# A change to a kernel

A Trainium2 kernel in raw Bass. Each change is traced through the code before it is run; then its result is given, and at the end why.

## The inputs

From the reference program:

~~~python
D_MODEL = 1024
BATCH = 1
SEQ = 256
DEPTH = 2
FOURIER_WIDTH = D_MODEL // 2
FOURIER_GROUPS = 4
CONV_WIDTH = D_MODEL // 2
CONV_KERNEL = 31
HEAD_DIM = 64
N_Q_HEADS = D_MODEL // HEAD_DIM
N_KV_HEADS = N_Q_HEADS // 4
WINDOW = 128
BLOCK = 128
ROPE_THETA = 10000.0
N_EXPERTS = 16
EXPERT_FF = D_MODEL
CAPACITY_FACTOR = 2
EPS = 1e-6
N_EVEN = (DEPTH + 1) // 2
N_ODD = DEPTH // 2
F32 = jnp.float32
D_FF = 2816
Q_BLOCK = 128
N_BRANCH = 3
SB_HEADS = 8
SB_HD = 64
MLA_HEADS = 8
MLA_NOPE = 64
MLA_ROPE = 32
MLA_V = 64
MLA_Q_LORA = 256
MLA_KV_LORA = 128
NSA_HEADS = 8
NSA_GROUPS = 2
NSA_REP = NSA_HEADS // NSA_GROUPS
NSA_HD = 64
CMP_LEN = 32
CMP_STRIDE = 16
CMP_HIDDEN = 128
SLC_LEN = 64
SLC_TOPK = 16
SLC_Q_CHUNK = 64
WIN = 512
FORCE_SCORE = 1e3
NEG_INF = -1e30
SB_W = SB_HEADS * SB_HD
NSA_KV_W = NSA_GROUPS * NSA_HD
N_IN = sum(IN_SIZES)
_drawn_inputs = setup_inputs
def setup_inputs(seed=0):
    out = dict(first_inputs(seed))
    for name, value in second_inputs(seed + 1).items():
        if name != "x":
            out[name + "_2"] = value
    return out
def setup_inputs(seed=0):
    import zlib
    import numpy as np
    out = dict(_drawn_inputs(seed))
    spreads = {}
    factors = {'mix_norm_g': 7.908,
     'ffn_norm_g': 4.654,
     'conv_b': 5.565,
     'conv_ln_g': 8.0,
     'conv_ln_b': 8.0,
     'attn_sink': 8.0,
     'router_b': 8.0,
     'mla_q_norm_2': 8.0,
     'mla_kv_norm_2': 5.108,
     'mla_qk_gain_q_2': 8.0,
     'mla_qk_gain_k_2': 8.0,
     'nsa_q_gain_2': 8.0,
     'nsa_k_gain_2': 8.0}
    for name, (base, spread) in spreads.items():
        noise = np.random.default_rng([zlib.crc32(name.encode()), seed]).standard_normal(out[name].shape)
        drawn = base * np.exp(spread * noise) if base else spread * noise
        out[name] = __import__('jax').numpy.asarray(drawn.astype(out[name].dtype))
    for name, factor in factors.items():
        out[name] = (out[name] * factor).astype(out[name].dtype)
    return out
~~~

## The kernel

This version passes the check below. Parts that the changes do not touch are left out, as marked.

~~~python
import itertools
import math
import numpy as np
import concourse.bass as bass
from concourse import mybir
from concourse.alu_op_type import AluOpType as ALU
F32 = mybir.dt.float32
I32 = mybir.dt.int32
F32R = mybir.dt.float32r
ACT = mybir.ActivationFunctionType
AX = mybir.AxisListType
P = 128
S = 256
TT = S // P
# ... lines 15 to 28 left out
HD = 64
# ... lines 30 to 33 left out
N_SLOT = 14
LENT = 6
SPLIT = 4
FILLS, FILL_W = 16, 256
# ... lines 38 to 42 left out
STEPS_A = (1, 1, 2)
STEPS_B = (1, 1, 1)
STEPS_C, SPACED, NSA_AFTER = 1, 2, 4
class Event:
    def __init__(self, nc, name, keys):
        self.name, self.sem, self.n = name, nc.alloc_semaphore("s_" + name), 0
        self.place = {key if type(key) is tuple else (key,): i + 1 for i, key in enumerate(keys)}
    def at(self, *key):
        key = key[0] if len(key) == 1 and type(key[0]) is tuple else key
        return self.sem, self.place[key]
    def inc(self, *key):
        key = key[0] if len(key) == 1 and type(key[0]) is tuple else key
        self.n += 1
        assert self.place[key] == self.n, (self.name, key, self.place[key], self.n)
        return self.sem, 1
class Line:
    def __init__(self, nc, name):
        self.sem, self.n, self.now = nc.alloc_semaphore("s_own_" + name), 0, None
    def own(self):
        self.n += 1
        self.now = (self.sem, self.n)
        return self.sem, 1
    def ev(self, event, *key):
        step = event.inc(*key)
        self.now = event.at(*key)
        return step
def keys(*dims):
    return list(itertools.product(*[range(d) if type(d) is int else d for d in dims]))
def run(steps):
    for _ in steps:
        pass
def spaced(steps, n):
    while True:
        for _ in range(n - 1):
            yield
        next(steps, None)
        yield
def weave(background, steps, *streams):
    streams = list(streams)
    while streams:
        for st in list(streams):
            for _ in range(st[1]):
                if next(st[0], streams) is streams:
                    streams.remove(st)
                    break
            for _ in range(steps):
                next(background, None)
# ... lines 90 to 96 left out
def constants():
# ... lines 98 to 123 left out
    cos, sin = _rope(np.arange(S), 32)
    c["cos64"], c["sin64"] = _tiles(cos), _tiles(sin)
    cos, sin = _rope(np.arange(S), 16)
    c["cos32"], c["sin32"] = _tiles(cos), _tiles(sin)
    ends = np.arange(16) * 16 + 31
    cos, sin = _rope(ends, 32)
# ... lines 130 to 150 left out
    out, at = {}, 0
# ... lines 152 to 185 left out
def pack_spectrum():
# ... lines 187 to 191 left out
    def cos(a, b):
        return np.cos(w * (a[:, None] * b[None, :] % CONV_N))
    def sin(a, b):
# ... lines 195 to 204 left out
def build(nc, A, consts, n_col, n_row):
    T, V, C, G, Y = nc.tensor, nc.vector, nc.scalar, nc.gpsimd, nc.sync
# ... lines 207 to 221 left out
    stat = sb("stat", 64)
    off, at = {}, 0
# ... lines 224 to 251 left out
    def K(name):
        a, n = off[name]
        return const_sb[:, a:a + n]
# ... lines 255 to 257 left out
    def row(name, a=0, n=None):
        o, full = row_off[name]
        return row_sb[:, o + a:o + a + (n or full - a)]
# ... lines 261 to 266 left out
        def __init__(self, plain, rounded, size, at=0):
# ... lines 268 to 282 left out
    def wide(ap, n):
        return ap.unsqueeze(1).broadcast_to([ap.shape[0], n, ap.shape[1]])
    def deep(ap, n):
        return ap.unsqueeze(2).broadcast_to([ap.shape[0], ap.shape[1], n])
# ... lines 287 to 316 left out
    at_.ang, at_.r, at_.cos, at_.sin = r.take(TT, 32), r.take(TT, 32), r.take(TT, 32), r.take(TT, 32)
# ... lines 318 to 321 left out
    at_.bufs = [(r.take(4, S), r.take(2, 4, P), r.take(32)) for _ in range(2)]
# ... lines 323 to 328 left out
    at_.t1, at_.t2 = r.take(8, 32), r.take(8, 32)
# ... lines 330 to 354 left out
    mx = Space()
# ... lines 356 to 358 left out
    mx.hT_high, mx.hT_low = hT_r, own_r[:, split_at, :].rearrange("p (k s) -> p k s", k=KT)
    mx.fill_high = [own_r[:, split_at + 1 + n, :] for n in range(2)]
    a, r = arena_from(0), lent_from(0)
    mx.oT = a.take(3, 4, S)
    mark_o = a.top
    mx.nq, mx.kv = a.take(TT, 512), a.take(TT, 512)
    mx.mla_sums, mx.mla_r, mx.nsa_sums = a.take(TT, 8), a.take(TT, 8), a.take(TT * 12)
    mx.kr_sums, mx.kr = a.take(TT), a.take(TT, 32)
    mx.vm = a.take(TT, 8, HD)
    mark_mla = a.top
    mx.mqT, mx.mkT = a.take(8, S), a.take(8, S)
    mx.k_squares = mx.mkT[:, 0:4, :].rearrange("p a s -> p (a s)").rearrange("p (t h d) -> p t h d", t=TT, h=8)
    mark_prep = a.top
    mx.merge, mx.low = r.take(3, TT, D), r.take(TT, 416)
    mx.ckT, mx.cvT = r.take(S), r.take(S)
    mx.gates = r.take(TT, 24)
    mark_sb = r.top
    mx.sqT, mx.skT, mx.sv = r.take(4, S), r.take(4, S), r.take(TT, 512)
    mx.z, mx.sp = r.take(2, 3 * P), r.take(2, 3 * P)
    mx.cT, mx.qm, mx.km = a.take(3, S), a.take(TT, 768), a.take(TT, 8, 96)
    mx.mt1, mx.mt2 = a.take(TT, 8, 16), a.take(TT, 8, 16)
    mx.kv5 = mx.kv.rearrange("p t (a b c) -> p t a b c", a=2, b=2)
    r = lent_from(mark_sb)
    mx.bufs = [(r.take(4, S), r.take(2, 4, P), r.take(32)) for _ in range(2)]
    a = arena_from(mark_prep)
    mx.qT, mx.kT = a.take(4, S), a.take(4, S)
    mark_nsa = a.top
    e = Room(early_f, None, EARLY)
    mx.TB, mx.hsb, mx.hTs = e.take(32, 2, 16), e.take(P), e.take(2, 32)
    mx.kc, mx.vc, mx.kcT = e.take(HD), e.take(HD), e.take(32)
    mx.ct1, mx.ct2, mx.rr = e.take(32), e.take(32), e.take(HD)
    nsa_slot = ring_sb[:, N_SLOT - LENT - 1, :]
    mx.qn = nsa_slot[:, 0:TT * 512].rearrange("p (t c) -> p t c", t=TT)
    mx.kd = nsa_slot[:, TT * 512:].rearrange("p (t a b d) -> p t a b d", t=TT, a=4, b=2)
    mx.nt1, mx.nt2 = rope_sb[:, 0], rope_sb[:, 1]
    a = arena_from(mark_nsa)
    mx.E, mx.pT = a.take(8, 32), a.take(8, P)
    a, r = arena_from(mark_o), lent_from(3 * TT * D)
    mx.y, mx.prod = a.take(TT, D), a.take(2, 512)
    a = arena_from(mark_mla)
    cut_bufs[("mo", 0)] = cut_bufs[("mo", 1)] = [(a.take(SLOT, rounded=True), a.take(SLOT, rounded=True)) for _ in range(2)]
    mx.oT_high, mx.oT_low = r.take(3, 4, S, rounded=True), r.take(3, 4, S, rounded=True)
    r = lent_from(3 * TT * D)
    mx.yT_high, mx.yT_low = r.take(KT, S, rounded=True), r.take(KT, S, rounded=True)
    class E:
        pass
    E.inputs, E.cols_in = nc.alloc_semaphore("s_inputs"), nc.alloc_semaphore("s_cols_in")
    E.late_in, E.bias_in = nc.alloc_semaphore("s_late_in"), nc.alloc_semaphore("s_bias_in")
    E.router_in = [nc.alloc_semaphore(f"s_router_in{n}") for n in range(2)]
    E.ident_in, E.x_in = nc.alloc_semaphore("s_ident_in"), nc.alloc_semaphore("s_x_in")
    E.cond_a = Event(nc, "cond_silu", keys(1))
    E.cond_v = Event(nc, "cond", ["zero", 0])
    E.mod_slice = Event(nc, "mod_products", keys(4, 12))
    E.mod_part = Event(nc, "mod_parts", keys(4))
    E.gate_part = Event(nc, "gate_parts", (0, 1, 3))
    E.ahead_part = Event(nc, "ahead_gate_part", keys(1))
    E.mod_cols = Event(nc, "mod_columns", [(m, c) for m in range(4) for c in range(2 if m == 2 else 1)])
    E.mod_biased = Event(nc, "mod_biased", [(m, c) for m in range(4) for c in range(2 if m == 2 else 1)])
    E.mod_gate = Event(nc, "mod_gate", [(m, n) for m in (0, 1, 3) for n in range(2)])
    E.gate_out = Event(nc, "gate_rows", [(m, n) for m in (0, 1, 2, 3) for n in range(2)])
    E.spread_v, E.spread_p = Event(nc, "spread_wide", keys(1)), Event(nc, "spread_products", keys(1))
    split_shift, split_gain, routed = (0, 2), (5, 6, 7, 8, 9, 10), (1, 3)
    E.x_new = Event(nc, "x_new", keys(11, (0, "half", 1)))
    E.norm_act = Event(nc, "norm_act", keys(11, ("sqrt0", "x0", "sqrt1", "x1")))
    E.norm_r0 = Event(nc, "norm_r0", keys(11))
    E.norm_dve = Event(nc, "norm_dve", keys(11, ("tail", "r1", "x1")))
    E.hT_pe = Event(nc, "hT_turned", [(u, k) for u in range(11) if u != 4 for k in range(KT)])
    E.hT_act = Event(nc, "hT_act", [(u, k) for u in range(4) for k in range(KT) if k % 2])
    E.hT_high = Event(nc, "hT_high", [(u, k) for u in range(11) if u in split_shift + split_gain for k in range(KT)])
    E.hT_dve = Event(nc, "hT_dve", [(u, k) for u in range(11) if u != 4 for k in range(KT) if u not in routed or k % 2 == 0])
    E.gained = Event(nc, "gained", keys(4))
    E.hT_sum = Event(nc, "hT_sum", [(u, k) for u in split_shift for k in range(0, KT, 2)])
# ... lines 431 to 433 left out
    E.cut_high, E.cut_low = Event(nc, "cut_high", pieces), Event(nc, "cut_low", pieces)
    final = {(st, c, n - 1) for st, c, n in stages if st != "mi"} | {("mo", c, p) for c in range(2) for p in (1, 3, 5)}
    products = {"fc": 6, "at": 6, "ff": FT, "mi": 9, "mo": 0}
    E.cut_used = Event(nc, "cut_multiplied", [(st, c, p) for st, c, n in stages for p in range(products[st], n)
                                              if (st, c, p) not in final])
    E.rows = Event(nc, "rows_product", [(st, c, p, b) for st, c, n in stages for p in range(n) if (st, c, p) in final
                                        for b in range(4)])
    E.fc_pe = Event(nc, "fc_pe", ["gate0", "gate1", "value0", "value1", "taps", ("f", 0), ("f", 1), "ahead", ("f", 2), ("f", 3), *[("back", j) for j in range(4)],
                                    "mean"] + [("ch", g) for g in range(4)] + ["var"] + [("seq", g) for g in range(4)])
    E.fc_act = Event(nc, "fc_act", [("sig", n) for n in range(TT)] + ["w", "wx"] + [("uf", n) for n in range(4)] +
                     [("conv", n) for n in range(4)] + [("mid", g) for g in range(4)] + [("std", 0)] + [("yf", g) for g in range(4)] +
                     [(s, n) for n in range(4) for s in ("silu", "yc")])
# ... lines 446 to 490 left out
    E.fill = Event(nc, "fill", keys(2, FILLS))
    E.filled = Event(nc, "filled", keys(2, FILLS))
# ... lines 493 to 503 left out
                                         [("k", n) for n in range(4)] + ["q", "k_var"] + [("qT", h) for h in range(0, 8, 2)] +
                                         ["k"] + [("kT", h) for h in range(0, 8, 2)]))
# ... lines 506 to 515 stand in the diff
    E.cs_dve = Event(nc, "cmp_probs", keys(2, TT, ("sub", "p", "pT", "o")))
    E.o_high, E.o_low = Event(nc, "o_high", keys(2, 3)), Event(nc, "o_low", keys(2, 3))
    E.opened = Event(nc, "opened", keys(2, 3))
    E.merged = Event(nc, "merged", keys(2, 3, 4))
    E.yT_pe = Event(nc, "yT_turned", keys(2, KT))
# ... lines 521 to 527 stand in the diff
        if st == "fc" and p < 6:
            return E.fc_pe.at(["gate0", "gate1", "value0", "value1", ("f", 1), ("f", 3)][p])
        if st == "at" and p < 6:
# ... lines 531 to 540 left out
    def rounded_slot(slot):
        return own_r[:, next(n for n in range(split_at) if slot_of[n] is slot), :]
# ... lines 543 to 564 left out
    def sync_program():
        own, lent = [*range(N_SLOT - LENT), N_SLOT], list(range(N_SLOT - LENT, N_SLOT))
        order, landed, owner = list(own), [0] * (N_SLOT + 1), [None] * (N_SLOT + 1)
        extra = [split_at + 1, split_at + 2, split_at + 3]
        def load(name, freed, *pieces):
# ... lines 570 to 577 left out
            got[name] = (slot_of[n], slot_sem[n], landed[n])
# ... lines 579 to 715 left out
    def tensor_program():
# ... lines 717 to 1051 left out
        def attention(units, base, score_banks=((0, 1), (2, 3)), turn_banks=(4, 5), out_bank=6, bufs=None, late=None, after=None):
# ... lines 1053 to 1101 left out
        def windowed():
# ... lines 1103 to 1128 left out
            T.wait_ge(*E.at_dve.at(("rope", 1)))
# ... lines 1130 to 1137 left out
            def other_queries():
                for _ in range(LATE_STEPS):
                    next(mod)
                T.wait_ge(*E.at_dve.at(("rope", 2)))
# ... lines 1142 to 1174 left out
        def stick_breaking(l, fill, first_fills):
# ... lines 1176 to 1223 left out
        def mla_prepare(l, fill):
# ... lines 1225 to 1255 left out
            for v, dst, ready in ((mx.qm, "qT", "q"), (mx.km.rearrange("p t h d -> p t (h d)"), "kT", "k")):
                yield
                T.wait_ge(*E.ml_dve.at(l, ready))
                v4 = v.rearrange("p t (h d) -> p t h d", d=96)
# ... lines 1260 to 1268 left out
        def compress(l):
            yield
            for c in range(2):
                T.wait_ge(*E.cm_dve.at(l, ("TB", c)))
                for part in range(2):
                    slot, *landed = got["cmp1", l, c, part]
                    T.wait_ge(*landed)
                    for n in range(16):
                        ii, j = part * 16 + n, n % 4
                        i = mm(psum[32 * j:32 * j + 32, 6, 0:P], mx.TB[:, ii].rearrange("p g n -> p (g n)"),
                               slot[:, n * P:(n + 1) * P], ii < 4, ii >= 28, tile_position=(0, 32 * j))
                    i.then_inc(*E.cm_pe.inc(l, (f"h{part}", c)))
                yield
                T.wait_ge(*E.cm_act.at(l, ("hsb", c)))
                mm(psum[:, 7, c * 32:(c + 1) * 32], mx.hsb, K("stack"), True, True).then_inc(*E.cm_pe.inc(l, ("turn", c)))
            yield
            slot, *landed = got["uq", l]
            T.wait_ge(*landed)
            T.wait_ge(*E.cm_act.at(l, ("gelu", 1)))
            for c in range(2):
                at = 1536 + c * HD
                i = mm(psum[0:32, 7, (1 + c) * HD:(2 + c) * HD], mx.hTs[:, c, :], slot[:, at:at + HD], True, True)
            i.then_inc(*E.cm_pe.inc(l, "out"))
            yield
# ... lines 1293 to 1299 stand in the diff
                for t in range(TT):
                    src = mx.qn[:, t, k * P:(k + 1) * P] if k < 4 else mx.kd[:, t, k - 4].rearrange("p a d -> p (a d)")
# ... lines 1302 to 1308 stand in the diff
            T.wait_ge(*E.ns_act.at(l, ("T", 7)))
            T.wait_ge(*E.cm_dve.at(l, "kcT"))
            for t in range(TT):
                if t:
                    T.wait_ge(*E.cs_dve.at(l, t - 1, "pT"))
                for h in range(8):
                    o = 64 * (h % 2)
                    i = mm(psum[:, 4 + h % 2, (h // 2) * 32:(h // 2 + 1) * 32], mx.qT[o:o + 64, h // 2, t * P:(t + 1) * P],
                           mx.kcT[o:o + 64, :], True, True)
                i.then_inc(*E.cs_pe.inc(l, t, "s"))
                yield
                if t:
                    T.wait_ge(*E.cs_dve.at(l, t - 1, "o"))
                next(fill, None)
                T.wait_ge(*E.cs_dve.at(l, t, "p"))
                for h in range(8):
                    i = tp(psum[0:32, 4 + h // 4, (h % 4) * P:(h % 4 + 1) * P], mx.E[:, (h % 2) * 4 + h // 2, :])
                i.then_inc(*E.cs_pe.inc(l, t, "turn"))
                yield
                next(fill, None)
                T.wait_ge(*E.cs_dve.at(l, t, "pT"))
                for h in range(8):
                    o = 64 * (h % 2)
                    i = mm(psum[o:o + 64, 6, (h // 2) * P:(h // 2 + 1) * P], mx.vc[0:32, :], mx.pT[0:32, h, :], True, True)
                i.then_inc(*E.cs_pe.inc(l, t, "o"))
                yield
        def mixer(l):
# ... lines 1336 to 1366 left out
            T.wait_ge(*E.cm_dve.at(l, "out"))
# ... lines 1368 to 1370 left out
            def fillers():
                for n in range(FILLS):
                    w = (mx.fill_high[n % 2], rounded_slot(got["fill", l, n][0]))
                    if n:
                        T.wait_ge(*E.filled.at(l, n - 1))
                    T.wait_ge(*E.fill_low.at(l, n))
                    for t in range(TT):
                        tok = slice(t * P, (t + 1) * P)
                        for k in range(KT):
                            i = mm3(psum[:, 7, t * FILL_W:(t + 1) * FILL_W], (high[:, k, tok], low[:, k, tok]),
                                    tuple(v[:, k * FILL_W:(k + 1) * FILL_W] for v in w), k == 0, k == KT - 1)
                            if k == 3 or (k == 7 and t == 0):
                                yield
                    i.then_inc(*E.fill.inc(l, n))
                    filled[0] += 1
                    yield
            def nsa_all():
                yield from nsa_prepare(l, fill)
                yield from compressed(l, fill)
            fill = fillers()
            mla = mla_prepare(l, fill)
# ... lines 1392 to 1404 left out
            for br in range(3):
# ... lines 1406 to 1411 left out
                if br == 1:
                    T.wait_ge(*E.filled.at(l, FILLS - 1))
# ... lines 1414 to 1448 left out
    mla_units = [dict(
# ... lines 1450 to 1452 left out
    nsa_units = [dict(
# ... lines 1454 to 1459 left out
    def scalar_program():
        def af(out, a, f, **kw):
            return C.activation(out, a, f, **kw)
        def cut(st, c, p, half=None, freed=None):
# ... lines 1464 to 1471 left out
            af(parts(st, c, p)[0][:, part], slot[:, part], ACT.Copy).then_inc(
# ... lines 1473 to 1508 left out
        def normalise(u):
# ... lines 1510 to 1514 left out
            def squares(t, cols, at):
# ... lines 1516 to 1662 left out
        def attention(units, base, score_banks=((0, 1), (2, 3)), turn_banks=(4, 5), out_bank=6, bufs=None, late=None, after=None):
# ... lines 1664 to 1697 left out
        def windowed():
# ... lines 1699 to 1721 left out
            def after(n):
# ... lines 1723 to 1754 left out
        def stick_breaking(l, fill, nsa_squares):
            for n in range(4):
                C.wait_ge(*E.sb_pe.at(l, "z", n))
                if n:
                    C.wait_ge(*E.sb_pe.at(l, "suffix", n - 1))
                af(mx.sp, psum[:, 0:2, 0:3 * P], ACT.Softplus).then_inc(*act.ev(E.sb_z, l, n))
                C.preload_act_table(ACT.Exp)
                yield
                next(fill, None)
                yield
                if n == 2:
                    nsa_squares()
                C.wait_ge(*E.sb_add.at(l, n))
                af(mx.z, mx.z, ACT.Exp).then_inc(*act.ev(E.sb_w, l, n))
                if n == 2:
                    C.wait_ge(*E.ns_dve.at(l, "var"))
                    af(mx.nsa_sums, mx.nsa_sums, ACT.Sqrt).then_inc(*act.ev(E.ns_act, l, "sqrt"))
                if n < 3:
                    C.preload_act_table(ACT.Softplus)
                next(fill, None)
                yield
        def mla_prepare(l, fill):
# ... lines 1777 to 1783 left out
            C.wait_ge(*E.cm_dve.at(l, "var"))
            af(stat[0:32, 0:1], stat[0:32, 0:1], ACT.Sqrt).then_inc(*act.ev(E.cm_act, l, "sqrt"))
# ... lines 1786 to 1815 left out
        def compress(l):
            def summed(c):
                C.wait_ge(*E.cm_pe.at(l, ("h1", c)))
                af(mx.hsb, psum[:, 6, 0:P], ACT.Copy).then_inc(*act.ev(E.cm_act, l, ("hsb", c)))
# ... lines 1820 to 1828 left out
        def nsa_prepare(l, fill):
            for n in range(NSA_AFTER):
                yield
            for k in range(1, KT, 2):
                C.wait_ge(*E.ns_pe.at(l, k))
                dst = mx.qT[:, k, :] if k < 4 else mx.kT[:, k - 4, :]
                af(dst, psum[:, 4 + k % 3, 0:S], ACT.Copy).then_inc(*act.ev(E.ns_act, l, ("T", k)))
            yield
        def compressed(l, fill):
            for t in range(TT):
                C.wait_ge(*E.cs_dve.at(l, t, "sub"))
                af(mx.E, mx.E, ACT.Exp).then_inc(*act.ev(E.cs_act, l, t))
                yield
                next(fill, None)
                yield
                next(fill, None)
                yield
        def fill_high(l, n):
            slot, *landed = got["fill", l, n]
            C.wait_ge(*landed)
            C.wait_ge(*(E.fill.at(l, n - 2) if n >= 2 else given_back[l][n]))
            af(mx.fill_high[n % 2], slot, ACT.Copy).then_inc(*act.ev(E.fill_high, l, n))
        def mixer(l):
# ... lines 1852 to 1865 left out
            for i2 in range(2):
                next(pieces)
                next(pieces)
                next(squeezed)
                if i2:
                    C.preload_act_table(ACT.Sigmoid)
                C.wait_ge(*E.mi_pe.at(l, ("t", 2 * i2 + 1)))
                dst, width = ((mx.sv, 512), (mx.low, LOW_W))[i2]
                af(dst[:, 1, :], psum[:, 2 * i2 + 1, 0:width], ACT.Copy).then_inc(*act.ev(E.mi_act, l, ("t", i2)))
            C.wait_ge(*E.mi_dve.at(l, ("t", 1)))
            af(mx.gates, psum[:, 2:4, LOW_W:LOW_W + GATE_W], ACT.Sigmoid).then_inc(*act.ev(E.mi_act, l, "gates"))
            filled = [0]
            def fillers():
                for n in range(FILLS):
                    yield
                    if n + 1 < FILLS:
                        fill_high(l, n + 1)
                    yield
                    yield
                    C.wait_ge(*E.fill.at(l, n))
                    out, c0 = ((mx.nq, 0), (mx.kv, 0), (mx.merge[:, 0], 0), (mx.merge[:, 0], 512), (mx.merge[:, 1], 0),
                               (mx.merge[:, 1], 512), (mx.merge[:, 2], 0), (mx.merge[:, 2], 512))[n // 2]
                    c0 += n % 2 * FILL_W
                    af(out[:, :, c0:c0 + FILL_W], psum[:, 7, :].rearrange("p (t c) -> p t c", t=TT), ACT.Copy).then_inc(
                        *act.ev(E.filled, l, n))
                    filled[0] += 1
                    yield
            def nsa_all():
                yield from nsa_prepare(l, fill)
                yield from compressed(l, fill)
            fill = fillers()
            mla = mla_prepare(l, fill)
            next(mla)
            fill_high(l, 0)
            def nsa_squares():
                while filled[0] < 2 * TT:
                    next(fill)
                C.wait_ge(*E.filled.at(l, 3))
                af(xn[:, :, 0:512], mx.nq, ACT.Square)
                af(xn[:, :, 512:768].rearrange("p t (a c) -> p t a c", a=2), mx.kv5[:, :, :, 0, :], ACT.Square).then_inc(
                    *act.ev(E.ns_act, l, "squares"))
            weave(fill, STEPS_A[0], (stick_breaking(l, fill, nsa_squares), STEPS_A[1]), (mla, STEPS_A[2]))
            weave(fill, STEPS_B[0], (attention(mla_units, 8 + 12 * l, [(0, 1)], [2], 3, mx.bufs), STEPS_B[1]), (nsa_all(), STEPS_B[2]))
            def o_high(br):
                af(mx.oT_high[:, br], mx.oT[:, br], ACT.Copy).then_inc(*act.ev(E.o_high, l, br))
            def after(n):
# ... lines 1912 to 1937 left out
        af(stat[:, 56:64], col("c"), ACT.Silu).then_inc(*act.ev(E.cond_a, 0))
# ... lines 1939 to 1950 left out
    def vector_program():
        def tt(out, a, b, op):
            return V.tensor_tensor(out, a, b, op)
        def ts(out, a, s1, s2=None, op0=ALU.mult, op1=None):
            if op1 is None:
                return V.tensor_scalar(out, a, s1, None, op0)
            return V.tensor_scalar(out, a, s1, s2, op0, op1)
        def stt(out, a, s, b, op0, op1):
            return V.scalar_tensor_tensor(out, a, s, b, op0, op1)
        def cp(out, a):
            return V.tensor_copy(out, a)
        def red(out, a, op):
            return V.tensor_reduce(out, a, AX.X, op)
        def alone(instruction):
            instruction.then_inc(*dve.own())
            V.wait_ge(*dve.now)
        def cut(st, c, p, half=None):
            slot = got[st, c, p][0]
# ... lines 1969 to 1972 left out
            tt(low[:, part], slot[:, part], high[:, part].bitcast(F32), ALU.subtract).then_inc(*dve.ev(E.cut_low, *key))
# ... lines 1974 to 2000 left out
        def first_r(u):
            V.wait_ge(*E.norm_act.at(u, "sqrt0"))
            V.reciprocal(stat[:, 4:5], stat[:, 2:3]).then_inc(*dve.ev(E.norm_r0, u))
        def normalise(u, piece=None):
# ... lines 2005 to 2009 left out
            V.tensor_tensor_reduce(out=xn[:, 1, half], in0=x[:, 1, half], in1=x[:, 1, half], scale=1.0 / D, scalar=EPS,
                                   op0=ALU.mult, op1=ALU.add, accum_out=stat[:, 51:52]).then_inc(*dve.ev(E.norm_dve, u, "tail"))
# ... lines 2012 to 2016 left out
            V.reciprocal(stat[:, 5:6], stat[:, 3:4]).then_inc(*dve.ev(E.norm_dve, u, "r1"))
            V.wait_ge(*dve.now)
# ... lines 2019 to 2021 left out
            ts(out, src, stat[:, 5:6]).then_inc(*dve.ev(E.norm_dve, u, "x1"))
# ... lines 2023 to 2033 left out
        def gain(u, layer, norm, mod_cols, biased_at):
            V.wait_ge(*E.mod_biased.at(*biased_at))
            stt(gain_col[:, :], mod_cols[:, 8:16], 1.0, col(norm, layer * 8, 8), ALU.add, ALU.mult).then_inc(*dve.ev(E.gained, u))
            V.wait_ge(*dve.now)
        def shifted_hT(u, mod_cols, piece=None):
            high, low = mix_parts
            for k in range(0, KT + 2, 2):
                if k < KT:
                    V.wait_ge(*E.hT_pe.at(u, k))
                    ts(hT[:, k, :], psum[:, k % 4, 0:S], gain_col[:, k:k + 1], mod_cols[:, k:k + 1], ALU.mult, ALU.add).then_inc(
# ... lines 2044 to 2046 left out
                for j in (k - 2, k - 1):
                    if j >= 0:
                        V.wait_ge(*E.hT_high.at(u, j))
                        tt(low[:, j, :], hT[:, j, :], high[:, j, :].bitcast(F32), ALU.subtract).then_inc(*dve.ev(E.hT_dve, u, j))
        def scaled_hT(u, high, low, scale):
            for k in range(KT):
                V.wait_ge(*E.hT_high.at(u, k))
                s1 = scale[:, k:k + 1]
                stt(low[:, k, :], psum[:, turned_in(u, k), 0:S], s1, high[:, k, :].bitcast(F32), ALU.mult, ALU.subtract).then_inc(
# ... lines 2056 to 2138 left out
        def experts(layer, ahead):
# ... lines 2140 to 2160 left out
            bufs = [m.affT, m.work, m.slotT, m.work, m.slotT]
# ... lines 2162 to 2201 left out
            for g in range(N_GRP):
                for n in range(2):
# ... lines 2204 to 2209 left out
                    cp(m.hidT[:, 4 * n:4 * n + 4, :], psum[:, 4 + n, :].rearrange("p (k c) -> p k c", k=4)).then_inc(
# ... lines 2211 to 2223 left out
        def attention(units, base, score_banks=((0, 1), (2, 3)), turn_banks=(4, 5), out_bank=6, bufs=None, late=None, after=None):
            def front(u, n):
# ... lines 2226 to 2236 left out
                V.wait_ge(*dve.now)
# ... lines 2238 to 2246 left out
            def finish(u, n):
                src = psum[:, out_bank, 0:2 * P].rearrange("p (a c) -> p a c", a=2)
                V.wait_ge(*E.pv.at(base + n))
                (tt(u["out"], u["out"], src, ALU.add) if u.get("add") else cp(u["out"], src)).then_inc(*dve.ev(E.o_out, base + n))
            def back(u, n):
# ... lines 2252 to 2259 left out
                tt(probs[:, :, 0:w], probs[:, :, 0:w], deep(st[:, 16:20], w), ALU.mult).then_inc(*dve.ev(E.probs, base + n))
# ... lines 2261 to 2277 left out
        def rope(dst1, dst2, s1, s2, cos, sin, t1, t2):
            tt(t1, s1, cos, ALU.mult)
            alone(tt(t2, s2, sin, ALU.mult))
            alone(tt(dst1, t1, t2, ALU.subtract))
            tt(t1, s2, cos, ALU.mult)
            alone(tt(t2, s1, sin, ALU.mult))
            return tt(dst2, t1, t2, ALU.add)
        def windowed():
# ... lines 2286 to 2290 left out
            def turns(n):
                V.wait_ge(*dve.now)
                for t in range(TT):
                    cos, sin = at_.cos[:, t, :], at_.sin[:, t, :]
# ... lines 2295 to 2306 left out
                i.then_inc(*dve.ev(E.at_dve, ("rope", n)))
            V.wait_ge(*E.at_act.at("cos"))
# ... lines 2309 to 2322 left out
            def turned(i, b):
# ... lines 2324 to 2326 left out
                cp(dst, psum[:, b, 0:S]).then_inc(*dve.ev(E.at_even, i // 2))
# ... lines 2328 to 2337 left out
            def after(n):
# ... lines 2339 to 2342 left out
            def o_low(hg):
                part = slice(2 * hg, 2 * hg + 2)
                V.wait_ge(*E.at_o_high.at(hg))
                tt(low[:, part, :], at_.oT[:, part, :], high[:, part, :].bitcast(F32), ALU.subtract).then_inc(*dve.ev(E.at_o_low, hg))
# ... lines 2347 to 2352 left out
        def swiglu(call, norm, layer):
# ... lines 2354 to 2360 left out
            def hid_low(f):
                V.wait_ge(*E.hid_high.at(call, f))
                tt(ff.hid_low[:, f, :], ff.hid[:, f % 2, :], ff.hid_high[:, f, :].bitcast(F32), ALU.subtract).then_inc(
# ... lines 2364 to 2382 left out
        def rope_in_place(s1, s2, cos, sin, t1, t2, t3, t4):
            tt(t1, s1, cos, ALU.mult)
            tt(t2, s2, sin, ALU.mult)
            tt(t3, s2, cos, ALU.mult)
# ... lines 2387 to 2417 stand in the diff
            two = ((0, 256), (256, 128))
            V.wait_ge(*E.mi_act.at(l, ("t", 1)))
            V.wait_ge(*dve.now)
            for j, (a, n_) in enumerate(two):
                alone(tt(tmp[:, :, 0:n_], mx.low[:, :, a:a + n_], mx.low[:, :, a:a + n_], ALU.mult))
                alone(red(sums[:, :, j], tmp[:, :, 0:n_], ALU.add))
                i = ts(sums[:, :, j], sums[:, :, j], 1.0 / n_, EPS, ALU.mult, ALU.add)
# ... lines 2425 to 2429 left out
            V.reciprocal(stat[0:32, 0:1], stat[0:32, 0:1]).then_inc(*dve.ev(E.cm_dve, l, "r"))
# ... lines 2431 to 2439 left out
            for k in range(3):
                V.wait_ge(*E.ml_pe.at(l, ("c", k)))
                g = col("mla_q_norm_2", l * 2 + k, 1) if k < 2 else col("mla_kv_norm_2", l, 1)
                ts(mx.cT[:, k, :], psum[:, 4 + k, 0:S], g).then_inc(*dve.ev(E.ml_dve, l, ("c", k)))
            g = row("mla_qk_gain_q_2", l * 96, 96)
            for n in range(4):
                V.wait_ge(*E.ml_pe.at(l, ("q", n)))
                dst, src = mx.qm[:, n // 2, n % 2 * 384:(n % 2 + 1) * 384], psum[:, 4 + n % 3, 0:384]
                tt(dst.rearrange("p (h d) -> p h d", d=96), src.rearrange("p (h d) -> p h d", d=96), wide(g, 4), ALU.mult).then_inc(
# ... lines 2449 to 2451 left out
            for n in range(4):
                V.wait_ge(*E.ml_pe.at(l, ("kv", n)))
                src = psum[:, 4 + (4 + n) % 3, :].rearrange("p (h d) -> p h d", d=P)
                tt(mx.km[:, n // 2, 4 * (n % 2):4 * (n % 2) + 4, 0:HD], src[:, :, 0:HD], wide(g[:, 0:HD], 4), ALU.mult).then_inc(
# ... lines 2456 to 2471 left out
            ts(sums, sums, 1.0 / 96, EPS, ALU.mult, ALU.add).then_inc(*dve.ev(E.ml_dve, l, "k_var"))
            def turned(dst, key, first, h):
                if h % 2 == 0:
                    V.wait_ge(*E.ml_pe.at(l, (key, h)))
                    cp(dst[0:96, h, :], psum[0:96, 4 + (first + h) % 3, 0:S]).then_inc(*dve.ev(E.ml_dve, l, (key, h)))
# ... lines 2477 to 2492 left out
        def compress(l):
            for c, (src, pe_name) in enumerate(((mx.ckT, "cmp_pos_k_2"), (mx.cvT, "cmp_pos_v_2"))):
# ... lines 2495 to 2497 left out
                else:
                    V.wait_ge(*dve.now)
                    V.wait_ge(*E.zeroed.at("TB"))
                for g in range(2):
                    o = 64 * g
                    for half in range(2):
# ... lines 2504 to 2507 left out
                        if g + half < 2:
                            i.then_inc(*dve.own())
                i.then_inc(*dve.ev(E.cm_dve, l, ("TB", c)))
                yield
            V.wait_ge(*E.cm_pe.at(l, "out"))
            cp(mx.kc[0:32, :], psum[0:32, 7, HD:2 * HD])
            cp(mx.vc[0:32, :], psum[0:32, 7, 2 * HD:3 * HD]).then_inc(*dve.ev(E.cm_dve, l, "out"))
        def squeezed_var(l):
            kc, rr = mx.kc[0:32, :], mx.rr[0:32, :]
            alone(tt(rr, kc, kc, ALU.mult))
            alone(red(stat[0:32, 0:1], rr, ALU.add))
            ts(stat[0:32, 0:1], stat[0:32, 0:1], 1.0 / HD, EPS, ALU.mult, ALU.add).then_inc(*dve.ev(E.cm_dve, l, "var"))
        def nsa_var(l):
            q_sums, k_sums = (mx.nsa_sums[:, a:b].rearrange("p (t h) -> p t h", t=TT) for a, b in ((0, 16), (16, 24)))
            V.wait_ge(*E.ns_act.at(l, "squares"))
# ... lines 2523 to 2573 stand in the diff
            for k in range(0, KT, 2):
                V.wait_ge(*E.ns_pe.at(l, k))
                dst = mx.qT[:, k, :] if k < 4 else mx.kT[:, k - 4, :]
                cp(dst, psum[:, 4 + k % 3, 0:S]).then_inc(*dve.ev(E.ns_dve, l, ("T", k)))
# ... lines 2578 to 2584 stand in the diff
            for t in range(TT):
                V.wait_ge(*E.cs_pe.at(l, t, "s"))
                for g in range(2):
                    for b in range(2):
                        i = stt(E4[:, b, 2 * g:2 * g + 2, :], psum[:, 4 + b, g * 64:(g + 1) * 64].rearrange("p (h n) -> p h n", n=32),
                                HD ** -0.5, wide(add[:, t, g, :], 2), ALU.mult, ALU.add)
# ... lines 2591 to 2596 stand in the diff
                    Eg = E4[:, :, 2 * g:2 * g + 2, :]
                    i = tt(Eg, Eg, ok[:, t, g, :].unsqueeze(1).unsqueeze(1).broadcast_to([P, 2, 2, 32]), ALU.mult)
                alone(i)
                alone(red(stat[:, 8:16], mx.E, ALU.add))
                alone(ts(stat[:, 8:16], stat[:, 8:16], 1e-30, op0=ALU.max))
                alone(V.reciprocal(stat[:, 16:24], stat[:, 8:16]))
                alone(tt(halves(stat[:, 16:24]), halves(stat[:, 16:24]), even_odd(mx.gates[:, t, 0:8]), ALU.mult))
# ... lines 2604 to 2609 stand in the diff
                yield
        def mixer(l):
            u = norm_of_mix[l]
# ... lines 2613 to 2616 left out
            for n in range(10):
                if n % 2 == 0:
# ... lines 2619 to 2621 left out
                    ts(dst, psum[:, 4 + n % 4, 0:S], sc).then_inc(*dve.ev(E.mi_dve, l, ("f", n)))
            squeezed = compress(l)
            next(squeezed)
            for i2 in range(2):
                next(pieces)
                next(pieces)
                if i2 == 0:
                    next(squeezed)
                V.wait_ge(*E.mi_pe.at(l, ("t", 2 * i2 + 1)))
# ... lines 2631 to 2651 stand in the diff
                next(pieces)
                if br == 0:
                    o_low(1)
# ... lines 2655 to 2667 left out
            for k in range(KT):
                V.wait_ge(*E.yT_high.at(l, k))
                tt(mx.yT_low[:, k, :], psum[:, 4 + k % 4, 0:S], mx.yT_high[:, k, :].bitcast(F32), ALU.subtract).then_inc(
# ... lines 2671 to 2675 left out
        V.memset(stat[:, 50:51], EPS).then_inc(*dve.ev(E.cond_v, "zero"))
        V.wait_ge(*E.cond_a.at(0))
        cp(cond[:, :, :], deep(stat[:, 56:64], 32)).then_inc(*dve.ev(E.cond_v, 0))
# ... lines 2679 to 2686 left out
        cp(busy_r[:, :], const_sb[:, shared_at:shared_at + 512]).then_inc(*dve.ev(E.busy, 0))
        slot, *landed = got["final_norm"]
        V.wait_ge(*landed)
        V.wait_ge(*E.norm_act.at(4, "x0"))
        tt(x[:, 0, :], xn[:, 0, :], slot[:, 0:D], ALU.mult).then_inc(*dve.ev(E.x_new, 4, 0))
        for key, at, half in (("half", E.norm_act.at(4, "x1"), slice(0, 512)), (1, E.norm_dve.at(4, "x1"), slice(512, D))):
            V.wait_ge(*at)
            tt(x[:, 1, half], xn[:, 1, half], slot[:, half], ALU.mult).then_inc(*dve.ev(E.x_new, 4, key))
        for layer in range(2):
            swiglu(2 * layer, "ffn1_norm_2", layer)
            mixer(layer)
            swiglu(2 * layer + 1, "ffn2_norm_2", layer)
# ... lines 2699 to 2710 stand in the diff
    vector_program()
    gpsimd_program()
# ... lines 2713 to 2742 left out
~~~

## The check

Each version is built for the chip and then run in the instruction-level simulator with its race detector on. The run must end, and the outputs must be finite and agree with the reference within bounds. A version can fail by a data race, a semaphore race, a deadlock, NaN or inf, wrong values, a read of memory that it has not written, or a refusal by the build. The simulator fills memory that was never written with NaN and refuses most reads of bytes that still belong to an earlier tile.

## Change 1, to the kernel above

~~~diff
--- before.py
+++ after.py
@@ -506,10 +506,10 @@
     E.cm_pe = Event(nc, "cmp_pe", keys(2, [(s, c) for c in range(2) for s in ("h0", "h1", "turn")] + ["out", "kcT"]))
     E.cm_act = Event(nc, "cmp_act", keys(2, [(s, c) for c in range(2) for s in ("hsb", "gelu")] + ["sqrt"]))
     E.cm_dve = Event(nc, "cmp_dve", keys(2, [("TB", 0), ("TB", 1), "out", "var", "r", "kcT"]))
-    E.cm_key = Event(nc, "cmp_key", keys(2))
+    E.cm_pool = Event(nc, "cmp_key", keys(2))
     E.ns_act = Event(nc, "nsa_act", keys(2, ["squares", "sqrt"] + [("T", k) for k in (1, 3, 5, 7)]))
     E.ns_dve = Event(nc, "nsa_dve", keys(2, ["var", "r"] + [("T", k) for k in (0, 2, 4, 6)]))
-    E.ns_roped = Event(nc, "nsa_roped", keys(2))
+    E.ns_pool = Event(nc, "nsa_roped", keys(2))
     E.ns_pe = Event(nc, "nsa_pe", keys(2, KT))
     E.cs_pe = Event(nc, "cmp_scores", keys(2, TT, ("s", "turn", "o")))
     E.cs_act = Event(nc, "cmp_exp", keys(2, TT))
@@ -521,7 +521,7 @@
     E.yT_high, E.yT_low = Event(nc, "yT_high", keys(2, KT)), Event(nc, "yT_low", keys(2, KT))
     slot_sem = [nc.alloc_semaphore(f"s_slot{n}") for n in range(N_SLOT + 1)]
     slot_of = [ring_sb[:, n, :] for n in range(N_SLOT)] + [arena[:, LAST_SLOT:LAST_SLOT + SLOT]]
-    act, dve = Line(nc, "act"), Line(nc, "dve")
+    act, dve, pool = Line(nc, "act"), Line(nc, "dve"), Line(nc, "pool")
     got, given_back = {}, []
     E.stored = nc.alloc_semaphore("s_stored")
     def multiplied(st, c, p):
@@ -1293,7 +1293,7 @@
         def nsa_prepare(l, fill):
             for n in range(NSA_AFTER):
                 yield
-            T.wait_ge(*E.ns_roped.at(l))
+            T.wait_ge(*E.ns_pool.at(l))
             for k in range(KT):
                 if k >= 3:
                     T.wait_ge(*(E.ns_act.at(l, ("T", k - 3)) if (k - 3) % 2 else E.ns_dve.at(l, ("T", k - 3))))
@@ -1302,7 +1302,7 @@
                     i = tp(psum[:, 4 + k % 3, t * P:(t + 1) * P], src)
                 i.then_inc(*E.ns_pe.inc(l, k))
             T.wait_ge(*E.ns_act.at(l, ("T", 5)))
-            T.wait_ge(*E.cm_key.at(l))
+            T.wait_ge(*E.cm_pool.at(l))
             tp(psum[:, 6, 0:32], mx.hsb[0:32, :]).then_inc(*E.cm_pe.inc(l, "kcT"))
             yield
         def compressed(l, fill):
@@ -2387,31 +2387,30 @@
             alone(tt(t4, s1, sin, ALU.mult))
             tt(s1, t1, t2, ALU.subtract)
             return tt(s2, t3, t4, ALU.add)
-        def stick_breaking(l):
-            keys_and_queries = nsa_rows(l)
+        def fill_low(l, n):
+            slot = got["fill", l, n][0]
+            V.wait_ge(*E.fill_high.at(l, n))
+            tt(rounded_slot(slot), slot, mx.fill_high[n % 2].bitcast(F32), ALU.subtract).then_inc(*dve.ev(E.fill_low, l, n))
+        def stick_breaking(l, fill):
             for n in range(4):
                 yield
                 V.wait_ge(*E.sb_z.at(l, n))
                 tt(mx.sp, mx.sp, wide(K("strict"), 2), ALU.mult).then_inc(*dve.ev(E.sb_sp, l, n))
+                next(fill, None)
                 yield
                 if n == 2:
                     nsa_var(l)
-                elif n == 3:
-                    next(keys_and_queries)
                 V.wait_ge(*E.sb_pe.at(l, "suffix", n))
                 if n:
                     V.wait_ge(*E.sb_pe.at(l, "pv", n - 1))
                 tt(mx.z, psum[:, 2:4, 0:3 * P], wide(K("strict_add"), 2), ALU.add).then_inc(*dve.ev(E.sb_add, l, n))
                 yield
+                next(fill, None)
                 if n == 2:
                     V.wait_ge(*E.ns_act.at(l, "sqrt"))
                     V.reciprocal(mx.nsa_sums, mx.nsa_sums).then_inc(*dve.ev(E.ns_dve, l, "r"))
-                if n >= 2:
-                    next(keys_and_queries)
                 V.wait_ge(*E.sb_pe.at(l, "pv", n))
                 cp(mx.oT[:, 0, n, :], psum[:, 2, 0:S]).then_inc(*dve.ev(E.sb_o, l, n))
-                if n >= 2:
-                    next(keys_and_queries, None)
         def mla_prepare(l):
             tmp = xn[:, :, 0:768]
             sums = mx.mla_sums
@@ -2523,51 +2522,6 @@
             red(q_sums, xn[:, :, 0:512].rearrange("p t (h d) -> p t h d", d=HD), ALU.add)
             alone(red(k_sums, xn[:, :, 512:768].rearrange("p t (h d) -> p t h d", d=HD), ALU.add))
             ts(mx.nsa_sums, mx.nsa_sums, 1.0 / HD, EPS, ALU.mult, ALU.add).then_inc(*dve.ev(E.ns_dve, l, "var"))
-        def squeezed_key(l):
-            kc, rr = mx.kc[0:32, :], mx.rr[0:32, :]
-            alone(ts(kc, kc, stat[0:32, 0:1]))
-            alone(tt(kc, kc, row("nsa_k_gain_2", l * HD, HD)[0:32], ALU.mult))
-            alone(rope(rr[:, 0:32], rr[:, 32:64], kc[:, 0:32], kc[:, 32:64], K("cos_cmp")[0:32], K("sin_cmp")[0:32],
-                       mx.ct1[0:32], mx.ct2[0:32]))
-            dup = mx.hsb[0:32, :].rearrange("p (a d) -> p a d", a=2)
-            cp(dup, wide(rr, 2)).then_inc(*dve.ev(E.cm_key, l))
-        def nsa_rows(l):
-            cos, sin = (K(n).rearrange("p (t d) -> p t d", t=TT) for n in ("cos64", "sin64"))
-            q_sums, k_sums = (mx.nsa_sums[:, a:b].rearrange("p (t h) -> p t h", t=TT) for a, b in ((0, 16), (16, 24)))
-            def keys_of(t):
-                return mx.kv5[:, t, :, 0, :].rearrange("p b (h d) -> p b h d", d=HD)
-            def over(a, n):
-                return a.unsqueeze(1).unsqueeze(1).broadcast_to([P, 2, 2, n])
-            V.wait_ge(*given_back[l][2])
-            for t in range(TT):
-                v4 = mx.nq[:, t, :].rearrange("p (h d) -> p h d", d=HD)
-                tt(v4, v4, wide(row("nsa_q_gain_2", l * HD, HD), 8), ALU.mult)
-            for t in range(TT):
-                i = tt(keys_of(t), keys_of(t), over(row("nsa_k_gain_2", l * HD, HD), HD), ALU.mult)
-            alone(i)
-            yield
-            for t in range(TT):
-                v4 = mx.nq[:, t, :].rearrange("p (h d) -> p h d", d=HD)
-                o4 = mx.qn[:, t, :].rearrange("p (h d) -> p h d", d=HD)
-                alone(rope(o4[:, :, 0:32], o4[:, :, 32:64], v4[:, :, 0:32], v4[:, :, 32:64], wide(cos[:, t, :], 8),
-                           wide(sin[:, t, :], 8), mx.nt1, mx.nt2))
-                yield
-            t1, t2 = (v[:, 0:4].rearrange("p (b h) d -> p b h d", b=2) for v in (mx.nt1, mx.nt2))
-            for t in range(TT):
-                k4 = keys_of(t)
-                o4 = mx.kd[:, t, :, 0, :].rearrange("p (b h) d -> p b h d", b=2)
-                alone(rope(o4[..., 0:32], o4[..., 32:64], k4[..., 0:32], k4[..., 32:64], over(cos[:, t, :], 32),
-                           over(sin[:, t, :], 32), t1, t2))
-            yield
-            V.wait_ge(*E.ns_dve.at(l, "r"))
-            for t in range(TT):
-                o4 = mx.qn[:, t, :].rearrange("p (h d) -> p h d", d=HD)
-                tt(o4, o4, deep(q_sums[:, t, :], HD), ALU.mult)
-                k3, kr = mx.kd[:, t, :, :, :], deep(k_sums[:, t, :], HD)
-                tt(k3[:, :, 1, :], k3[:, :, 0, :], kr, ALU.mult)
-                i = tt(k3[:, :, 0, :], k3[:, :, 0, :], kr, ALU.mult)
-            i.then_inc(*dve.ev(E.ns_roped, l))
-            squeezed_key(l)
         def nsa_prepare(l):
             for n in range(NSA_AFTER):
                 yield
@@ -2578,7 +2532,7 @@
             V.wait_ge(*E.cm_pe.at(l, "kcT"))
             cp(mx.kcT, psum[:, 6, 0:32]).then_inc(*dve.ev(E.cm_dve, l, "kcT"))
             yield
-        def compressed(l):
+        def compressed(l, fill):
             E4 = mx.E.rearrange("p (b a) n -> p b a n", b=2)
             ok = K("cmp_ok").rearrange("p (t g n) -> p t g n", t=TT, g=2)
             add = K("cmp_add").rearrange("p (t g n) -> p t g n", t=TT, g=2)
@@ -2591,6 +2545,7 @@
                 alone(i)
                 alone(red(stat[:, 0:8], mx.E, ALU.max))
                 tt(mx.E, mx.E, deep(stat[:, 0:8], 32), ALU.subtract).then_inc(*dve.ev(E.cs_dve, l, t, "sub"))
+                next(fill, None)
                 yield
                 V.wait_ge(*E.cs_act.at(l, t))
                 for g in range(2):
@@ -2604,6 +2559,7 @@
                 tt(mx.E, mx.E, deep(stat[:, 16:24], 32), ALU.mult).then_inc(*dve.ev(E.cs_dve, l, t, "p"))
                 V.wait_ge(*E.cs_pe.at(l, t, "turn"))
                 cp(mx.pT[0:32, :, :], psum[0:32, 4:6, :].rearrange("p b (h c) -> p (b h) c", h=4)).then_inc(*dve.ev(E.cs_dve, l, t, "pT"))
+                next(fill, None)
                 yield
                 V.wait_ge(*E.cs_pe.at(l, t, "o"))
                 cp(mx.oT[:, 2, :, t * P:(t + 1) * P], psum[:, 6, :].rearrange("p (a c) -> p a c", a=4)).then_inc(*dve.ev(E.cs_dve, l, t, "o"))
@@ -2631,21 +2587,31 @@
                 dst, width = ((mx.sv, 512), (mx.low, LOW_W))[i2]
                 cp(dst[:, 0, :], psum[:, 2 * i2, 0:width]).then_inc(*dve.ev(E.mi_dve, l, ("t", i2)))
             run(squeezed)
+            def fillers():
+                for n in range(1, FILLS):
+                    yield
+                    fill_low(l, n)
+                    yield
+                    yield
+                    yield
             def nsa_all():
                 yield from nsa_prepare(l)
-                yield from compressed(l)
+                yield from compressed(l, fill)
+            fill_low(l, 0)
+            fill = fillers()
             mla = mla_prepare(l)
             next(mla)
-            weave(iter(()), 0, (stick_breaking(l), STEPS_A[1]), (mla, STEPS_A[2]))
+            weave(fill, STEPS_A[0], (stick_breaking(l, fill), STEPS_A[1]), (mla, STEPS_A[2]))
             V.wait_ge(*E.ml_act.at(l, ("kT", 7)))
-            weave(iter(()), 0, (attention(mla_units, 8 + 12 * l, [(0, 1)], [2], 3, mx.bufs), STEPS_B[1]), (nsa_all(), STEPS_B[2]))
+            weave(fill, STEPS_B[0], (attention(mla_units, 8 + 12 * l, [(0, 1)], [2], 3, mx.bufs), STEPS_B[1]), (nsa_all(), STEPS_B[2]))
             def o_low(br):
                 V.wait_ge(*E.o_high.at(l, br))
                 tt(mx.oT_low[:, br], mx.oT[:, br], mx.oT_high[:, br].bitcast(F32), ALU.subtract).then_inc(*dve.ev(E.o_low, l, br))
             def after(n):
                 if n in (5, 6):
                     cut("mo", l, 0, n - 5)
-            weave(iter(()), 0, (attention(nsa_units, 12 + 12 * l, bufs=mx.bufs, after=after), 1))
+            weave(spaced(fill, SPACED), STEPS_C, (attention(nsa_units, 12 + 12 * l, bufs=mx.bufs, after=after), 1))
+            run(fill)
             o_low(0)
             pieces = cuts("mo", l, 10, first=False)
             for br in range(3):
@@ -2699,12 +2665,64 @@
     def gpsimd_program():
         G.wait_ge(*E.x_new.at(3, 1))
         G.memset(mx.TB, 0.0).then_inc(*E.zeroed.inc("TB"))
+        def tt(out, a, b, op):
+            return G.tensor_tensor(out, a, b, op)
+        def alone(instruction):
+            instruction.then_inc(*pool.own())
+            G.wait_ge(*pool.now)
+        def rope(dst1, dst2, s1, s2, cos, sin, t1, t2):
+            tt(t1, s1, cos, ALU.mult)
+            alone(tt(t2, s2, sin, ALU.mult))
+            alone(tt(dst1, t1, t2, ALU.subtract))
+            tt(t1, s2, cos, ALU.mult)
+            alone(tt(t2, s1, sin, ALU.mult))
+            return tt(dst2, t1, t2, ALU.add)
+        def squeezed_key(l):
+            kc, rr = mx.kc[0:32, :], mx.rr[0:32, :]
+            G.wait_ge(*E.cm_dve.at(l, "r"))
+            alone(tt(kc, kc, stat[0:32, 0:1].broadcast_to([32, HD]), ALU.mult))
+            alone(tt(kc, kc, row("nsa_k_gain_2", l * HD, HD)[0:32], ALU.mult))
+            alone(rope(rr[:, 0:32], rr[:, 32:64], kc[:, 0:32], kc[:, 32:64], K("cos_cmp")[0:32], K("sin_cmp")[0:32],
+                       mx.ct1[0:32], mx.ct2[0:32]))
+            dup = mx.hsb[0:32, :].rearrange("p (a d) -> p a d", a=2)
+            G.tensor_copy(dup, wide(rr, 2)).then_inc(*E.cm_pool.inc(l))
+        def nsa_prepare(l):
+            cos, sin = (K(n).rearrange("p (t d) -> p t d", t=TT) for n in ("cos64", "sin64"))
+            q_sums, k_sums = (mx.nsa_sums[:, a:b].rearrange("p (t h) -> p t h", t=TT) for a, b in ((0, 16), (16, 24)))
+            def keys_of(t):
+                return mx.kv5[:, t, :, 0, :].rearrange("p b (h d) -> p b h d", d=HD)
+            def over(a, n):
+                return a.unsqueeze(1).unsqueeze(1).broadcast_to([P, 2, 2, n])
+            G.wait_ge(*E.ns_act.at(l, "squares"))
+            G.wait_ge(*given_back[l][2])
+            for t in range(TT):
+                v4 = mx.nq[:, t, :].rearrange("p (h d) -> p h d", d=HD)
+                tt(v4, v4, wide(row("nsa_q_gain_2", l * HD, HD), 8), ALU.mult)
+            for t in range(TT):
+                i = tt(keys_of(t), keys_of(t), over(row("nsa_k_gain_2", l * HD, HD), HD), ALU.mult)
+            alone(i)
+            for t in range(TT):
+                v4 = mx.nq[:, t, :].rearrange("p (h d) -> p h d", d=HD)
+                o4 = mx.qn[:, t, :].rearrange("p (h d) -> p h d", d=HD)
+                alone(rope(o4[:, :, 0:32], o4[:, :, 32:64], v4[:, :, 0:32], v4[:, :, 32:64], wide(cos[:, t, :], 8),
+                           wide(sin[:, t, :], 8), mx.nt1, mx.nt2))
+            t1, t2 = (v[:, 0:4].rearrange("p (b h) d -> p b h d", b=2) for v in (mx.nt1, mx.nt2))
+            for t in range(TT):
+                k4 = keys_of(t)
+                o4 = mx.kd[:, t, :, 0, :].rearrange("p (b h) d -> p b h d", b=2)
+                alone(rope(o4[..., 0:32], o4[..., 32:64], k4[..., 0:32], k4[..., 32:64], over(cos[:, t, :], 32),
+                           over(sin[:, t, :], 32), t1, t2))
+            G.wait_ge(*E.ns_dve.at(l, "r"))
+            for t in range(TT):
+                o4 = mx.qn[:, t, :].rearrange("p (h d) -> p h d", d=HD)
+                tt(o4, o4, deep(q_sums[:, t, :], HD), ALU.mult)
+                k3, kr = mx.kd[:, t, :, :, :], deep(k_sums[:, t, :], HD)
+                tt(k3[:, :, 1, :], k3[:, :, 0, :], kr, ALU.mult)
+                i = tt(k3[:, :, 0, :], k3[:, :, 0, :], kr, ALU.mult)
+            i.then_inc(*E.ns_pool.inc(l))
         for layer in range(2):
-            for n in range(FILLS):
-                slot = got["fill", layer, n][0]
-                G.wait_ge(*E.fill_high.at(layer, n))
-                G.tensor_tensor(rounded_slot(slot), slot, mx.fill_high[n % 2].bitcast(F32), ALU.subtract).then_inc(
-                    *E.fill_low.inc(layer, n))
+            squeezed_key(layer)
+            nsa_prepare(layer)
     sync_program()
     tensor_program()
     scalar_program()
~~~

### Trace

1. Hunks in order.
 - `E.cm_key`/`E.ns_roped` become `E.cm_pool`/`E.ns_pool`, same semaphore strings and keys.
 - A third `Line`, `pool`, allocates one semaphore.
 - The PE waits in `nsa_prepare` are renamed.
 - Vector: `fill_low(l, n)` arrives (`rounded_slot(slot)`, `mx.fill_high[n % 2]`, event `fill_low`), `stick_breaking` takes `fill`, and `keys_and_queries` goes.
 - `squeezed_key` and `nsa_rows` leave Vector.
 - `compressed` takes `fill`.
 - `mixer` gains `fillers`, weaves them, and ends with `run(fill)`.
 - GpSimd: `squeezed_key` and `nsa_prepare` arrive, touching `kc, rr, hsb, ct1, ct2, nq, kv, qn, kd, nt1, nt2, nsa_sums, stat[0:32, 0:1]`; its fill loop goes.

2. Names. The printed readers of the old events are the two PE waits, both renamed. `E.cm_pool.inc(l)` looks up `(l,)`, present in `keys(2)`; layers 0 and 1 give counts 1 and 2. `fill_low` is issued as (0,0)..(0,15),(1,0)..(1,15): 0 comes before `fillers`, 1..15 inside. The `assert` in `inc` holds if its left-out key list is layer-major, the order the old GpSimd loop issued.

3. Operand legality. The new Pool operands are all SBUF: no `psum` appears in either function. `stat[0:32, 0:1].broadcast_to([32, HD])` replaces a pointer scalar with a step-0 tensor operand over the same 32 partitions. The 4-D forms `[P, 2, 2, n]` are one partition dim and three free dims. `fill_low` on Vector is a two-SBUF-input subtract into a rounded view, the same shape as `cut`. Legal.

4. Do Pool's own dependencies hold? In `rope`, `tt(t1, ...)` carries no increment; `alone(tt(t2, ...))` does. The Trainium skill's GPSIMD page says consecutive Pool instructions are no barrier between cores, while a semaphore fires only when all eight cores complete, and each core is FIFO. So t2's completion implies t1's on every core. `dst1` is waited before `t1` is rewritten. The gains end with `alone(i)`, and each rope call ends with the outer `alone`. In the last loop `k3[:, :, 1, :]` reads half 0 and the next instruction overwrites half 0: the same partitions, hence the same core, but with no wait between. The waited pairs are ordered.

5. Does `squeezed_key` read finished data? `kc` is written by `cp(mx.kc ...)`, then `squeezed_var`, then ACT's sqrt, then the reciprocal that increments `cm_dve` "r". Pool waits on "r" first. `rr` was last used by Vector before "var", so it is covered. `hsb` was last read by PE's `("turn", 1)`, which precedes gelu, "out", "var" and "r". Is `stat[0:32, 0:1]` overwritten too early? The next printed writer in this phase is `red(stat[:, 0:8], mx.E, ALU.max)`, after `cs_pe "s"`, after `cm_dve "kcT"`, after `cm_pe "kcT"`, after `cm_pool`. Attention uses `st` from `mx.bufs`. That chain closes it.

6. Does `nsa_prepare` on Pool read finished data? `nq` is filled by ACT for n=0,1 and `kv` for n=2,3. ACT waits `filled` 3, squares both, and increments "squares"; Pool waits on that before its in-place gain, so both the read after write and the write after ACT's read are ordered. The value halves `kv5[..., 1, :]` are disjoint from the key halves `[:, t, :, 0, :]`. The slot of `qn`/`kd` is guarded by `given_back[l][2]`, as it was on Vector. `nsa_sums` is read after `ns_dve "r"`. PE reads `qn`/`kd` only after `ns_pool`; `mx.y`, which overlays `nq`, is written after attention that depends on PE's turns.

7. Temporaries. `nt1, nt2 = rope_sb[:, 0], rope_sb[:, 1]` now belong to Pool while Vector runs `mla_prepare` concurrently. Could Vector use `rope_sb` there? `rope_in_place` needs four temporaries, and `mt1, mt2` supply two; the calls are in left-out lines. No printed MLA line touches `rope_sb`, and `xn[:, :, 768:1024]` is free beside `tmp`. This cannot be settled from print.

8. Constants. `row(...)` and `K("cos64")` come by DMA whose waits are left out. Pool reaches them after "r" and "squares", which follow Vector and ACT work; the exact input waits are not printed.

9. Could Vector's new place for `fill_low` deadlock? Vector's `fillers` yields before `fill_low(n)` and three times after, so `fill_low(n)` is issued at step 4n-2: 2, 6, 10, ..., 58. ACT's `fill_high(n)` is at step 4n-2 and its `filled(n)` at 4n+4. PE starts fill n at 4n+1 and ends it at 4n+4. So `fill_low(n)` needs `fill_high(n)`, which needs `fill(n-2)` at PE step 4n-4: two steps earlier. PE needs `fill_low(n)` three steps after it is issued.

10. Do the step counts agree? Phase A gives two background steps a round while both streams live. Vector's explicit steps fall in rounds 2,4,5,7,8,10,11,13; ACT's in 2,3,5,6,8,9,11,12. Leaving out fill steps inside `mla_prepare`, after round 3 the counts are 7 and 8, and before the round 9 stick step both are 13+5=18. A lag of one fits the slack of three. At round 9 `nsa_var` waits "squares", which needs fills 0..3; `fill_low` 3 was issued at step 10 and 5 at step 18. ACT's squares precede its `sb_add(2)` wait, so no cycle forms there.

11. Middle and end. In phase B the compressed streams have matching explicit steps: Vector after "sub" and "pT", ACT and PE two each per t. With 12 rounds of nsa_all this adds about 24+4, on top of about 26 from phase A, reaching about 54 of 64. `fill_low(15)` at 58 is thus due in phase C. `run(fill)` comes before `o_low(0)`; a cycle would need PE or ACT to hold fills back behind `o_low`. PE's `filled(15)` wait stands at `br == 1`; the code before is left out, but the count finishes by phase C.

12. PE's new blocker: it waits `ns_pool` before `cm_pool`; Pool does the key first, needing only "r", then rows, needing "squares", `given_back` and `ns_dve "r"` (round 10). None needs later PE work. Queue order is consistent.

13. `dve.now` under interleaving. A fill may move `dve.now` to a later Vector instruction, whose completion on a strict FIFO queue covers the earlier ones. Semaphores stay single-writer: `fill_low` only from Vector, `s_own_pool` only from Pool. No wait is met by two increments.

14. Weighing. No fault is established. The riskiest new access is Pool's in-place gain on `nq`/`kv`, closed by `G.wait_ge(*E.ns_act.at(l, "squares"))`; the remaining doubt is a hidden Vector use of `rope_sb`, which would be a data race. The forecast is that it passes.

Verdict before the run: it passes the check (chance of passing: 80 in 100).

### Result

The version deadlocked.

~~~text
DeadlockException: Deadlock detected!
simulate(): machine quiescent with 52 timeline(s) still parked — deadlock:
  core 0 I-1109: parked on SemWait { wait: SyncWait { sync_type: semaphore, id: 183, ant_name: Some("s_mla_pe"), wait_mode: sem_ge_imm, wait_value: Some(7), wait_reg: None }, receive_overhead_ns: 0 }
  core 0 I-14206: parked on SemWait { wait: SyncWait { sync_type: semaphore, id: 185, ant_name: Some("s_mla_dve"), wait_mode: sem_ge_imm, wait_value: Some(1), wait_reg: None }, receive_overhead_ns: 8 }
  core 0 I-16871: parked on SemWait { wait: SyncWait { sync_type: semaphore, id: 172, ant_name: Some("s_fill_high"), wait_mode: sem_ge_imm, wait_value: Some(1), wait_reg: None }, receive_overhead_ns: 7 }
  core 0 I-18835: parked on SemWait { wait: SyncWait { sync_type: semaphore, id: 188, ant_name: Some("s_cmp_dve"), wait_mode: sem_ge_imm, wait_value: Some(5), wait_reg: None }, receive_overhead_ns: 35 }
[cut]
~~~

## Trying a fix

The message, cut after four rows, parks one wait on `s_fill_high` at 1, one on `s_mla_dve` at 1 and one on `s_cmp_dve` at 5. Change 1 put `fill_low(l, 0)` before Vector's `next(mla)`, so Vector waits for `fill_high` 1 first. ACT runs its own `next(mla)` before `fill_high(l, 0)`; likely in that first part it waits for `cm_dve` "var", count 4. Vector likely makes that count and "r", count 5, in `mla_prepare`, behind its parked wait. Pool's `squeezed_key` waits for the 5, and PE likely for the first MLA result. A repair can let Vector's first MLA part precede the fill. Moving the call after `next(mla)` mirrors ACT and keeps fill 0 ahead of the weave; `fillers` starts at 1 and has no such slip.

~~~diff
--- before.py
+++ after.py
@@ -2598,8 +2598,8 @@
                 yield from nsa_prepare(l)
                 yield from compressed(l, fill)
-            fill_low(l, 0)
             fill = fillers()
             mla = mla_prepare(l)
             next(mla)
+            fill_low(l, 0)
             weave(fill, STEPS_A[0], (stick_breaking(l, fill), STEPS_A[1]), (mla, STEPS_A[2]))
             V.wait_ge(*E.ml_act.at(l, ("kT", 7)))
~~~

Vector now serves ACT's first MLA part before it waits for the first high fill, and ACT can then issue that fill, so the ring opens. The order of `fill_low` events stays 0 to 15 per layer and no buffer changes. The risk is in left-out yields: Vector's first MLA part may need a PE product behind fill 0. A later deadlock or a hidden use of `rope_sb` may also have been masked. Passing is more likely than not. Chance of passing: 80 in 100.

The patched version passed the check.

The run confirms that moving `fill_low(l, 0)` behind Vector's `next(mla)` ends the deadlock and bares no second fault; the patched version was not run on a chip. It does not settle the guesses at left-out lines: which wait held ACT, and that PE owned the `s_mla_dve` row, which by build order is likelier ACT's. The patch cures the fault. It gives up only issuing the first subtract ahead of Vector's first MLA part.

## Why change 1 failed

The deciding rule is from the code, with the Trainium skill's PSUM page that the ScalarE and VectorE queues are strict FIFO: a later instruction cannot pass a waiting one. Before the change GpSimd issued the subtract, so Vector never waited there. The skill's page on debugging hangs lists unsatisfiable semaphore waits as a cause, so a chip would hang too (not run).

The trace in hindsight. Step 9 went wrong. It asked whether Vector's new `fill_low` could deadlock but tested only n of 1 and above, by step numbers inside `fillers`. Index 0 lies outside: step 2 itself noted that 0 comes before `fillers`, and nothing then compared its place on the two engines, which the printed mixers show.

Step 12 called the order consistent, saying the key needs only "r", without tracing that "r" comes from Vector's `mla_prepare`, behind the same wait. Its "None needs later PE work" stands: "squares" needs fills 0 to 3, but PE must issue those before its `ns_pool` wait, or the patched version would have hung too.

The 4n-2, 4n+4 and rounds in steps 9 and 10 hold on the printed lines, but they start after the point of the deadlock. Step 7's `rope_sb` doubt was not a finding, and the patched version ran with no race reported.

To carry over. When a wait moves to another engine's queue, compare, for the un-looped first item too, what stands behind it there with what its producer's engine must wait for before posting it: if the producer needs anything that stands behind the wait, neither can move.
